# A change to a kernel

A Trainium2 kernel in raw Bass for eight cores. Each change is traced through the code before it is run; then its result is given, and at the end why.

## The inputs

From the reference program:

~~~python
D_MODEL = 1024
BATCH = 1
SEQ = 512
DEPTH = 1
BRANCH_WIDTH = D_MODEL // 2
A_DK = 64
A_DV = 2 * A_DK
A_HEADS = BRANCH_WIDTH // A_DV
A_QK = A_HEADS * 2 * A_DK
B_DK = 64
B_DV = 64
B_HEADS = BRANCH_WIDTH // B_DV
B_GROUPS = 2
B_HPG = B_HEADS // B_GROUPS
CMP_LEN = 32
CMP_STRIDE = 16
SLC_LEN = 64
SLC_TOPK = 16
WIN = 512
PHI_HIDDEN = 256
N_NSA_BRANCH = 3
C_WIDTH = BRANCH_WIDTH
C_WINDOWS = (2, 4, 8, 16)
C_GROUPS = len(C_WINDOWS)
C_GDIM = C_WIDTH // C_GROUPS
N_BRANCH = 3
Q_BLOCK = 128
EPS = 1e-6
NEG_INF = -1e30
BIG = 1e30
SPLIT_SIZES = (A_QK, A_QK, BRANCH_WIDTH, BRANCH_WIDTH,
               B_HEADS * B_DK, N_NSA_BRANCH * 2 * B_GROUPS * B_DK,
               B_HEADS * N_NSA_BRANCH, BRANCH_WIDTH,
               C_WIDTH, C_WIDTH,
               N_BRANCH * D_MODEL)
N_IN = sum(SPLIT_SIZES)
kernel_name = 'hybrid_diff_nsa_pool_block'
_drawn_inputs = setup_inputs
def setup_inputs(seed: int = 0) -> dict:
    key = jax.random.key(seed)
    ks = jax.random.split(key, 20)
    L, D = DEPTH, D_MODEL
    nrm = lambda k, shape, s: jax.random.normal(k, shape, jnp.float32) * s
    return {
        'x': nrm(ks[0], (BATCH, SEQ, D), 1.0),
        'norm_g': 1.0 + nrm(ks[1], (L, D), 0.1),
        'w_in': nrm(ks[2], (L, D, N_IN), D ** -0.5),
        'a_q_g': 1.0 + nrm(ks[3], (L, A_DK), 0.1),
        'a_k_g': 1.0 + nrm(ks[4], (L, A_DK), 0.1),
        'a_lam': nrm(ks[5], (L, 4, A_DK), 0.1),
        'a_subln_g': 1.0 + nrm(ks[6], (L, A_DV), 0.1),
        'b_q_g': 1.0 + nrm(ks[7], (L, B_DK), 0.1),
        'b_k_g': 1.0 + nrm(ks[8], (L, N_NSA_BRANCH, B_DK), 0.1),
        'b_cmp_pos': nrm(ks[9], (L, 2, CMP_LEN, B_DK), 0.1),
        'b_phi_w1': nrm(ks[10], (L, 2, CMP_LEN * B_DK, PHI_HIDDEN), (CMP_LEN * B_DK) ** -0.5),
        'b_phi_w2': nrm(ks[11], (L, 2, PHI_HIDDEN, B_DK), PHI_HIDDEN ** -0.5),
        'c_w': nrm(ks[12], (L, C_GROUPS, C_GDIM, C_GDIM), C_GDIM ** -0.5),
        'c_scale': 1.0 + nrm(ks[13], (L, C_WIDTH), 0.1),
        'w_branch': nrm(ks[14], (L, N_BRANCH, BRANCH_WIDTH, D), BRANCH_WIDTH ** -0.5),
        'w_out': nrm(ks[15], (L, D, D), D ** -0.5),
    }
def setup_inputs(seed=0):
    import zlib
    import numpy as np
    out = dict(_drawn_inputs(seed))
    spreads = {}
    factors = {'a_lam': 17.954, 'b_q_g': 8.0, 'b_k_g': 8.0, 'b_cmp_pos': 6.185, 'a_k_g': 2.889}
    for name, (base, spread) in spreads.items():
        noise = np.random.default_rng([zlib.crc32(name.encode()), seed]).standard_normal(out[name].shape)
        drawn = base * np.exp(spread * noise) if base else spread * noise
        out[name] = __import__('jax').numpy.asarray(drawn.astype(out[name].dtype))
    for name, factor in factors.items():
        out[name] = (out[name] * factor).astype(out[name].dtype)
    return out
~~~

## The kernel

This version passes the check below. Parts that the changes do not touch are left out, as marked.

~~~python
import math
from contextlib import ExitStack
import numpy as np
import concourse.bass as bass
from concourse import mybir
F32, F32R, BF16 = mybir.dt.float32, mybir.dt.float32r, mybir.dt.bfloat16
ALU, ACT, AX = mybir.AluOpType, mybir.ActivationFunctionType, mybir.AxisListType
P = 128
NCORES = 8
EPS, NEG = 1e-6, -1e30
G, HALO = 2, 16
# ... lines 12 to 43 stand in the diff
    AH = BW // (2 * DK)
    BH = BW // DK
    HPG = BH // G
    CP = SEQ // CMP_STRIDE
    NCMP = CP - 1
    CMP_LEN = 2 * CMP_STRIDE
    LP = CMP_LEN // 2
    HID, NH = 256, 2
    NG = 3 * HPG
# ... lines 53 to 59 stand in the diff
    steps = [s if len(s) > 1 else s + (0,) for s in steps]
    def chunk_of(name):
# ... lines 62 to 68 left out
    kv_tiles = [(c, t) for c in KV for t in range(2 if c == "cmp" else NT)]
    LAST = {"sw": 7, "cmp": 3, "ak": 7, "av": 7}
    k_tiles = [("sw", t) for t in range(NT)] + [("ak", t) for t in range(NT)]
# ... lines 72 to 77 left out
    TANHS = [s[1] for s in steps if s[0] == "drain" and s[1] in ("ag", "bg", "cg", "ph")]
    MGS = [s[1] for s in steps if s[0] == "drain" and s[1][:2] == "mg"]
    def drains_dve():
        for s in steps:
            if s[0] == "qn":
# ... lines 83 to 96 stand in the diff
    tr_jobs = [s for s in steps if s[0] in TR_KINDS]
    sc_jobs = [s for s in steps if s[0] in ("sc", "csc")]
# ... lines 99 to 105 left out
    with ctx:
        def sem(name):
            return ctx.enter_context(nc.semaphore(name))
        def sb(name, shape, dt, c=ctx):
            return c.enter_context(nc.sbuf_tensor(name, shape, dt))
        ring = sb("ring", [P, NSLOT, ITEM], F32)
        kv_hi, kv_lo = sb("kv_hi", [P, NUNIT, UNIT], F32R), sb("kv_lo", [P, NUNIT, UNIT], F32R)
        early = ExitStack()
        KB_hi, KB_lo = sb("KB_hi", [P, 2, SEQ], F32R, early), sb("KB_lo", [P, 2, SEQ], F32R, early)
        early.close()
        early = ExitStack()
        late = sb("late_sb", [P, 4 * P + 4 * Q], F32, early)
        pT, oC, oBg = (sb(n, [P, 4, Q], F32, early) for n in ("pT", "oC", "oBg"))
# ... lines 119 to 131 stand in the diff
        oB = sb("oB", [P, HPG, Q], F32)
        ident, identb, ones = sb("ident", [P, P], F32), sb("identb", [P, P], BF16), sb("ones", [P, P], F32)
# ... lines 134 to 146 stand in the diff
        T2 = sb("T2", [P, 2, G, SEQ], F32)
        X = sb("X", [P, LP, 2, G * CP], F32)
        early = ExitStack()
        WT = sb("WT", [P, AH, NT, Q], F32, early)
# ... lines 151 to 160 stand in the diff
        early = ExitStack()
        xr, y_, mT = sb("xr_sb", [P, BW], F32, early), sb("y_", [P, BW], F32, early), sb("mT", [P, NK, Q], F32, early)
        oA = sb("oA", [P, 4, Q], F32, early)
        early.close()
        hT_hi, hT_lo = sb("hT_hi", [P, NK, SEQ], F32R), sb("hT_lo", [P, NK, SEQ], F32R)
# ... lines 166 to 172 stand in the diff
        HTk = T2f[:, o_:o_ + NH * G * CP].rearrange("p (n r) -> p n r", n=NH)
        o_ += NH * G * CP
# ... lines 175 to 178 left out
        kcn = T2f[0:G * CP, o_:o_ + 2 * DK].rearrange("p (a d) -> p a d", a=2)
        o_ += 2 * DK
# ... lines 181 to 186 stand in the diff
        def col(a, n=1):
            return st[:, a:a + n]
# ... lines 189 to 192 left out
        rk = col(74, 32).rearrange("p (a h) -> p a h", a=4)
        PARTS = [(0, 1), (1, 2), (2, 4), (4, 6), (6, 8)]
        def part(k):
            return [i for i, (a, b) in enumerate(PARTS) if a <= k < b][0]
# ... lines 197 to 210 stand in the diff
        th_made, gated, mg_done, u_done, g3_tanh, g3_done, pT_done = (sem(n) for n in (
            "th_made", "gated", "mg_done", "u_done", "g3_tanh", "g3_done", "pT_done"))
        q_normed, lam_s, lam_e, fac_done = sem("q_normed"), sem("lam_s"), sem("lam_e"), sem("fac_done")
        scores, maxed, exped, scaled = sem("scores"), sem("maxed"), sem("exped"), sem("scaled")
        x_pad, x_made = sem("x_pad"), [sem("x_made_dve"), sem("x_made_pool")]
        kc_ss, kc_rs, kc_done, ptc_zero = sem("kc_ss"), sem("kc_rs"), sem("kc_done"), sem("ptc_zero")
        oa_done, merged, out_done = sem("oa_done"), sem("merged"), sem("out_done")
        dve_link, act_link, pool_link = sem("dve_link"), sem("act_link"), sem("pool_link")
# ... lines 219 to 234 left out
        def wait_made(eng, c):
            if c in SMALL:
                eng.wait_ge(small_made, SMALL.index(c) + 1)
            else:
                wait_own(eng, last_item(c))
# ... lines 240 to 262 left out
        def wait_unit_used(eng, u):
            c, k = SPLITS[u]
            if k == LAST[c]:
                eng.wait_ge(kv_made, kv_tiles.index((c, 1 if c == "cmp" else NT - 1)) + 1)
            else:
                eng.wait_ge(used_kv, len([1 for c_, k_ in SPLITS[:u + 1] if k_ != LAST[c_]]))
        def wait_kv_made(eng, c, t):
# ... lines 270 to 286 stand in the diff
        def wait_tr_free(eng, job):
            if tr_jobs.index(job):
                eng.wait_ge(tr_free, tr_jobs.index(job))
        def wait_tr_drained(eng, job):
            eng.wait_ge(tr_free, tr_jobs.index(job) + 1)
        def free_tr(ins):
            ins.then_inc(tr_free, 1)
        def wait_hi(eng, job):
            eng.wait_ge(tr_hi, hi_jobs.index(job) + 1)
# ... lines 296 to 299 left out
        def bc(v, shape):
            while len(v.shape) < len(shape):
                v = v.unsqueeze(len(v.shape))
            return v.broadcast_to(shape)
        def blocks_of(eng, c):
            for g in range(G):
                b = T2[:, c, g, :]
                src = bass.AP(b.tensor, b.offset, [list(b.ap[0]), [2, LP], [CMP_STRIDE, NCMP]])
                ins = eng.tensor_tensor(X[:, :, c, g * CP:g * CP + NCMP], src,
                                        bc(pos[:, c * LP:(c + 1) * LP], [P, LP, NCMP]), ALU.add)
            return ins
# ... lines 311 to 322 stand in the diff
                if n >= NSLOT:
                    was = STREAM[n - NSLOT]
                    c = chunk_of(was)
                    if c in KV:
                        sp.wait_ge(lo_done, unit(c, 4 * int(was.split(".")[1]) + 3) + 1)
                    else:
                        wait_own(sp, was)
                sp.dma_start(ring[:, n % NSLOT, :], wst[n]).then_inc(ring_in[n % NSLOT], 16)
# ... lines 331 to 336 left out
        def _(pool):
# ... lines 338 to 352 left out
            def power(dst, src, scale, add):
                link(pool.tensor_scalar(dst, src, scale, add, ALU.mult, ALU.add))
                return pool.tensor_tensor(dst, dst, half_pow[0:dst.shape[0], :].broadcast_to(list(dst.shape)), ALU.pow)
            for step in steps:
# ... lines 357 to 363 stand in the diff
                    link(pool.tensor_tensor(sqo[:, 0:2, :], sqo[:, 0:2, :], sqo[:, 2:4, :], ALU.add))
                    pool.tensor_tensor(sso[:, :], sqo[:, 0, :], sqo[:, 1, :], ALU.add)
# ... lines 366 to 372 left out
                    pool.sem_inc(ro_done, 1)
                elif kind == "sums":
# ... lines 375 to 384 stand in the diff
                        ins = power(dst, src, 1.0 / DK, e2[:, step[2]:step[2] + 1])
                    elif kind == "qs":
# ... lines 387 to 401 left out
                elif kind == "phi2":
                    pool.wait_ge(kc_ss, 1)
                    power(krs[0:G * CP, :], kss[0:G * CP, :], 1.0 / DK, EPS).then_inc(kc_rs, 1)
# ... lines 405 to 408 left out
                    pool.memset(PTc, 0.0).then_inc(ptc_zero, 1)
                    pool.wait_ge(ptc_zero, 1)
# ... lines 411 to 423 stand in the diff
                kind, a = step[0], step[1]
                if kind == "x":
                    if a == 0:
                        act.wait_ge(c_in, 16)
                    act.wait_ge(x_in[part(a)], 16)
                    act.activation(hT_hi[:, a, :], xall[:, a, :], ACT.Copy, scale=gcol[:, a:a + 1]).then_inc(hT_hi_done, 1)
                elif kind == "split":
                    u = unit(a, step[2])
                    name, raw = raw_of(a, step[2])
                    if a == "sw":
                        act.wait_ge(sw_in[part(step[2])], 16)
                    else:
                        wait_loaded(act, name)
                    if u >= NUNIT:
# ... lines 438 to 444 stand in the diff
                    act.activation(xall[:, 4 * a:4 * a + 4, :], xall[:, 4 * a:4 * a + 4, :], ACT.Square).then_inc(sqx_done, 1)
# ... lines 446 to 448 left out
                elif kind == "rrow":
                    wait_tr_made(act, step)
                    act.activation(rall[:, :], tr_bank, ACT.Copy).then_inc(tr_free, 1)
                    wait_tr_drained(act, step)
                    act.sem_inc(rrow_done, 1)
                elif kind == "kd":
                    t = step[2]
                    wait_kv_made(act, a, t)
# ... lines 457 to 484 stand in the diff
                        act.wait_ge(ss_done, j - 1)
                    act.activation(sqk[:, j % 2, 0:HB], own_bank("pva")[:, 0:HB], ACT.Square).then_inc(sq_done, 1)
                elif kind == "ktd":
# ... lines 488 to 490 left out
                    if a == "ak":
                        act.activation(KA_hi[:, :, t * P:(t + 1) * P], tr_bank.rearrange("p (b s) -> p b s", b=AH), ACT.Copy).then_inc(tr_hi, 1)
# ... lines 493 to 495 left out
                elif kind == "qtd":
# ... lines 497 to 499 left out
                    src = halves(tr_bank)
                    act.activation(four(Q_hi[0:Q, u0:u0 + 4, 0:Q]), src[0:Q], ACT.Copy)
                    act.activation(four(Q_hi[Q:2 * Q, u0:u0 + 4, Q:2 * Q]), src[Q:2 * Q], ACT.Copy).then_inc(tr_hi, 1)
                elif kind == "drain":
                    if a in ("ag", "bg", "cg"):
# ... lines 505 to 511 left out
                        act.activation(th[:, :], own_bank(a)[:, 0:HB], ACT.Tanh, scale=hro).then_inc(th_made, 1)
                    elif a == "ph":
# ... lines 514 to 517 left out
                        act.activation(th[:, :], own_bank(a)[:, 0:HB], ACT.Tanh, scale=0.5).then_inc(th_made, 1)
# ... lines 519 to 526 stand in the diff
                        act.wait_ge(ro_done, 1)
                        act.activation(G3[:, :, :].rearrange("p a j -> p (a j)"), own_bank(a)[:, 0:NG], ACT.Tanh, scale=hro).then_inc(g3_tanh, 1)
                    elif a == "cu":
                        wait_made(act, a)
                        act.activation(U[:, :], own_bank(a)[0:QH, :], ACT.Copy, scale=r80[0:QH, :]).then_inc(u_done, 1)
                    elif a == "pool":
                        wait_made(act, a)
                        act.activation(pT[:, :, :].rearrange("p g t -> p (g t)"), own_bank(a)[:, 0:4 * Q], ACT.Copy).then_inc(pT_done, 1)
# ... lines 535 to 564 left out
                elif kind == "gtr":
                    wait_tr_made(act, step)
                    src = halves(tr_bank)
# ... lines 568 to 580 left out
                elif kind == "htr":
                    wait_tr_made(act, step)
                    src = tr_bank[:, 0:NH * P].rearrange("p (n c r) -> p c n r", n=NH, c=2)
# ... lines 584 to 605 left out
        def _(dve):
# ... lines 607 to 609 left out
            for step in steps:
# ... lines 611 to 619 left out
                elif kind == "ssum":
# ... lines 621 to 624 left out
                    if a == 1:
# ... lines 626 to 632 stand in the diff
                    dve.tensor_copy(fold[0:Q, :], ident[0:Q, 0:Q])
# ... lines 634 to 668 left out
                elif kind in ("ks", "qs"):
                    job = ("k",) + step[1:] if kind == "ks" else step
                    j = sq_jobs.index(job)
                    nh = BH if a == "ak" else 4
                    dve.wait_ge(sq_done, j + 1)
                    if j >= 4:
                        dve.wait_ge(rk_done, j - 3)
                    dve.reduce_sum(ssk[:, j % 4, 0:nh], sqk[:, j % 2, 0:nh * DK].rearrange("p (h d) -> p h d", d=DK), AX.X).then_inc(ss_done, 1)
                elif kind == "kn":
# ... lines 678 to 696 stand in the diff
                    dve.wait_ge(rk_done, j + 1)
# ... lines 698 to 713 left out
                elif kind == "qtd":
                    wait_hi(dve, ("qtr", a))
                    u0 = 0 if a == "aq" else AH
                    src = halves(tr_bank)
# ... lines 718 to 732 left out
                elif kind == "drain":
# ... lines 734 to 738 left out
                    elif a[:2] == "pv":
                        wait_made(dve, a)
                        src = own_bank(a)[:, 0:HB].rearrange("p (a q) -> p a q", a=HPG)
# ... lines 742 to 753 left out
                elif kind == "mx":
                    n = pt_jobs.index(("pt", a))
                    dve.wait_ge(scores, sc_jobs.index(("sc", a)) + 1)
                    dve.tensor_reduce(negmax[:, n % 2:n % 2 + 1], PS[:, B_SC, :], AX.X, ALU.max, negate=True).then_inc(maxed, 1)
                elif kind == "ps":
# ... lines 759 to 763 left out
                    c = scl[:, n % 2:n % 2 + 1]
# ... lines 765 to 778 stand in the diff
                    link(dve.tensor_tensor(zag[:, :], zag[:, :], t, ALU.mult))
                    dve.sem_inc(oa_done, 1)
                elif kind == "cmpd":
                    wait_kv_made(dve, "cmp", a)
# ... lines 783 to 802 left out
                elif kind == "csc":
                    dve.wait_ge(scores, sc_jobs.index(step) + 1)
                    sc = PS[:, B_SC, 0:P].rearrange("p (a b) -> p a b", a=HPG)
# ... lines 806 to 829 left out
                    link(dve.scalar_tensor_tensor(y_[:, h], S[0][:, h], 1.0, half_bank("wb0", a), ALU.add, ALU.mult))
# ... lines 831 to 839 left out
                    dve.tensor_tensor(acc[:, h], half_bank("wo", a), xr[:, h], ALU.add).then_inc(out_done, 1)
        @block.tensor
        def _(pe):
# ... lines 843 to 845 left out
            def own_piece(name):
                c, i = chunk_of(name), int(name.split(".")[1])
                w = ring[:, slot_of(name), :]
                bank = own_bank(c)
# ... lines 850 to 926 left out
            def transposes(step, views):
                wait_tr_free(pe, step)
                for i, v in enumerate(views):
                    n = v.shape[0]
                    ins = pe.transpose(tr_bank[0:v.shape[1], i * n:(i + 1) * n], v, ident[0:n, 0:n])
                ins.then_inc(tr_made, 1)
            def blocks(z, n):
                return [z[:, i * P:(i + 1) * P] for i in range(n)]
            for step in steps:
                kind, a = step[0], step[1]
                if kind == "own":
# ... lines 938 to 944 stand in the diff
                            ins = pe.matmul(bank[rows_(g), 0:NG], ho[:, k, HALO:QH], bbg_w[:, k, g * NG:(g + 1) * NG], start=k == 0, stop=k == NK - 1)
                    ins.then_inc(small_made, 1)
                elif kind == "osum":
                    pe.wait_ge(sso_done, 1)
                    pe.matmul(tr_bank[:, 0:2], sso2[:, :], ones[:, 0:2], start=True, stop=True)
                    pe.matmul(tr_bank[0:QH, 2:4], sso[:, :], ones[:, 0:2], start=True, stop=True).then_inc(tr_made, 1)
                elif kind == "sums":
                    pe.wait_ge(ssum_done, 2)
# ... lines 953 to 960 left out
                elif kind == "kv":
                    k = step[2]
                    u = unit(a, k)
                    pe.wait_ge(lo_done, u + 1)
# ... lines 965 to 971 stand in the diff
                        ins = three(PS[:, t, :], s, m, k == 0, k == NK - 1)
                        if k == NK - 1:
                            ins.then_inc(kv_made, 1)
                    if k != NK - 1:
                        ins.then_inc(used_kv, 1)
                elif kind == "cmp":
                    u = unit("cmp", a)
                    pe.wait_ge(lo_done, u + 1)
                    for k in (2 * a, 2 * a + 1):
                        for c in range(2):
# ... lines 982 to 986 left out
                            if k == NK - 1:
                                ins.then_inc(kv_made, 1)
                    if a != 3:
                        ins.then_inc(used_kv, 1)
                elif kind == "ktr":
# ... lines 992 to 998 stand in the diff
                elif kind == "qtr":
                    pe.wait_ge(q_normed, [s[1] for s in steps if s[0] == "qn"].index(a) + 1)
# ... lines 1001 to 1036 left out
                elif kind == "pv":
                    bank = small_bank(f"pv{a}")
# ... lines 1039 to 1050 left out
                elif kind == "pva":
                    bank = small_bank("pva")
# ... lines 1053 to 1061 left out
                elif kind == "pool":
                    bank = small_bank("pool")
# ... lines 1064 to 1068 left out
                elif kind == "cw":
                    bank = small_bank("cw")
# ... lines 1071 to 1077 left out
                elif kind == "htr":
                    wait_drained(pe, "ph")
                    transposes(step, blocks(zh, 2))
# ... lines 1081 to 1087 stand in the diff
                        for n in range(NH):
                            ins = pe.matmul(tr_bank[:, (1 + g) * DK:(2 + g) * DK], HTv[:, n, g].rearrange("p r b -> p (r b)"), w2[:, 1, n, :],
# ... lines 1090 to 1100 left out
def kernel(x, norm_g, w_in, a_q_g, a_k_g, a_lam, a_subln_g, b_q_g, b_k_g, b_cmp_pos, b_phi_w1, b_phi_w2, c_w, c_scale,
           w_branch, w_out):
    from concourse.bass_utils import run_bass_kernel_spmd
    S, D = x.shape[1:]
    q, bw, dk = S // NCORES, D // 2, 64
    w, at, widths = w_in[0], 0, {}
    for n, size in (("aq", bw), ("ak", bw), ("av", bw), ("ag", bw), ("bq", bw), ("cmp", 4 * dk), ("sw", 8 * dk), ("bbg", 24),
                    ("bg", bw), ("cu", bw), ("cg", bw), ("mg0", D), ("mg1", D), ("mg2", D)):
        widths[n] = w[:, at:at + size]
# ... lines 1110 to 1113 left out
    bank = {n: by_k(widths[n], 8 if n == "cmp" else 4) for n in ("aq", "ak", "av", "ag", "bq", "cmp", "sw", "bg", "cu", "cg")}
    bank.update({f"mg{b}": by_k(widths[f"mg{b}"], 2) for b in range(3)})
    bank["ph"] = b_phi_w1[0].reshape(2, 4, 4, P, 256).transpose(1, 3, 2, 0, 4).reshape(4, P, ITEM)
    bank["wb0"], bank["wb2"] = by_k(w_branch[0, 0], 2), by_k(w_branch[0, 2], 2)
# ... lines 1118 to 1131 stand in the diff
        band = np.zeros((P, 4, q), np.float32)
        for g, n in enumerate(WINDOWS):
# ... lines 1134 to 1148 stand in the diff
    r = run_bass_kernel_spmd(nc, maps, core_ids=list(range(NCORES)))
    return np.concatenate([r.results[c]["out"] for c in range(NCORES)])[None]
~~~

## The check

Each version is built for the chip and then run in the instruction-level simulator with its race detector on. The run must end, and the outputs must be finite and agree with the reference within bounds. A version can fail by a data race, a semaphore race, a deadlock, NaN or inf, wrong values, a read of memory that it has not written, or a refusal by the build. The simulator fills memory that was never written with NaN and refuses most reads of bytes that still belong to an earlier tile.

## Change 1, to the kernel above

~~~diff
--- before.py
+++ after.py
@@ -12,32 +12,32 @@
 CMP_STRIDE = 16
 LAM_INIT = 0.8 - 0.6 * math.exp(-0.3 * 0)
 WINDOWS = (2, 4, 8, 16)
-STREAM = """sw.0 sw.1 bq.0 bq.1 ag.0 ag.1 aq.0 aq.1 cmp.0 bg.0 bg.1 ak.0 ph.0 ph.1 ph.2 ph.3 ak.1 cg.0 cg.1 cu.0 cu.1 av.0
-    mg0.0 mg0.1 mg0.2 mg0.3 mg1.0 mg1.1 av.1 mg1.2 mg1.3 mg2.0 mg2.1 mg2.2 mg2.3 wb2.0 wb2.1 wb1.0 wb1.1 wb0.0 wb0.1
-    wo.0 wo.1 wo.2 wo.3""".split()
+STREAM = """sw.0 sw.1 bq.0 bq.1 ag.0 ag.1 aq.0 aq.1 cmp.0 bg.0 bg.1 cg.0 ak.0 cg.1 mg0.0 mg0.1 mg0.2 ak.1 mg0.3 ph.0 ph.1 ph.2 ph.3
+    mg1.0 av.0 mg1.1 mg1.2 mg1.3 cu.0 av.1 cu.1 mg2.0 mg2.1 mg2.2 mg2.3 wb2.0 wb2.1 wb1.0 wb1.1 wb0.0 wb0.1 wo.0 wo.1 wo.2 wo.3""".split()
 ITEM = 2048
 SCHEDULE = """
-    x 0, split sw 0, x 1, split sw 1, x 2, split sw 2, x 3, split sw 3, kv sw 0, ownh, x 4, x 5, kv sw 1, x 6, x 7,
-    split sw 4, kv sw 2, osum, ssq 0, split sw 5, ssum 0, kv sw 3, own bq.0, ssq 1, split sw 6, consts, kv sw 4, ssum 1,
-    split sw 7, own bq.1, qs bq, kv sw 5, bbg, sums, qn bq, kv sw 6, own ag.0, drain bbg, gates, kv sw 7, own ag.1, drain ag,
-    rdiag, split cmp 0, split cmp 1, kd sw 0, ks sw 0, qtr bq, qtd bq, kd sw 1, ks sw 1, own aq.0, gate ag, kd sw 2, kn sw 0,
-    ks sw 2, kn sw 1, kd sw 3, ks sw 3, own aq.1, rrow, qs aq, ktr sw 0, ktd sw 0, kn sw 2, kn sw 3, cmp 0, split cmp 2, qn aq,
-    ktr sw 1, ktd sw 1, own bg.0, cmp 1, split cmp 3, sc 4, mx 4, qtr aq, qtd aq, own bg.1, cmp 2, split ak 0, ps 4, drain bg,
-    pt 4, sc 5, mx 5, ptd 4, cmp 3, split ak 1, ps 5, gate bg, kv ak 0, split ak 2, cmpd 0, cmpd 1, pt 5, ptd 5, sc 6, mx 6, kv ak 1, split ak 3,
-    xb 0, xb 1, ps 6, gtr bg, pt 6, ptd 6, sc 7, mx 7, kv ak 2, split ak 4, ps 7, own ph.0, kv ak 3, pt 7, ptd 7, split ak 5, sc 8, mx 8, own ph.1, pv 0, kv ak 4,
-    split ak 6, ps 8, drain pv0, pt 8, ptd 8, sc 9, mx 9, own ph.2, kv ak 5, split ak 7, ps 9, pt 9, ptd 9, own ph.3, drain ph, sc 10, mx 10,
-    kv ak 6, split av 0, ps 10, htr, pt 10, ptd 10, sc 11, mx 11, late, own cg.0, kv ak 7, split av 1, ps 11, phi2, kd ak 0, ks ak 0,
-    own cg.1, drain cg, kctr, pt 11, ptd 11, kd ak 1, kn ak 0, ks ak 1, gate cg, own cu.0, kd ak 2, kn ak 1, ks ak 2, pv 1, csc,
-    kd ak 3, kn ak 2, ks ak 3, drain pv1, cps, split av 2, ktr ak 0, ktd ak 0, own cu.1, ktr ak 1, ktd ak 1, kn ak 3, drain cu, cpt, split av 3,
-    kv av 0, gtr cg, pv 2, drain pv2, own mg0.0, split av 4, kv av 1, ktr ak 2, ktd ak 2, pool, drain pool,
-    own mg0.1, split av 5, kv av 2, ktr ak 3, ktd ak 3, own mg0.2, split av 6, kv av 3, sc 0, mx 0, own mg0.3, drain mg0, ps 0, split av 7,
-    kv av 4, pt 0, ptd 0, sc 1, mx 1, cw, drain cw, own mg1.0, ps 1, kv av 5, pt 1, ptd 1, sc 2, mx 2, own mg1.1, own mg1.2, ps 2,
-    kv av 6, pt 2, ptd 2, sc 3, mx 3, own mg1.3, drain mg1, own mg2.0, ps 3, kv av 7, pt 3, ptd 3, kd av 0, kd av 1, kd av 2, kd av 3,
-    own mg2.1, own mg2.2, own mg2.3, drain mg2, own wb2.0, own wb2.1, merge 2, pva, own wb1.0, oa, own wb1.1, merge 1, otr, otd,
+    x 0, split sw 0, x 1, split sw 1, x 2, split sw 2, x 3, split sw 3, kv sw 0, x 4, x 5, split sw 4, kv sw 1, x 6, x 7, split sw 5,
+    kv sw 2, ssq 0, ssum 0, split sw 6, kv sw 3, ssq 1, ssum 1, ownh, split sw 7, kv sw 4, consts, kv sw 5, own bq.0, sums, osum,
+    kv sw 6, own bq.1, qs bq, kv sw 7, bbg, rdiag, qn bq, drain bbg, own ag.0, qtr bq, kd sw 0, ks sw 0, qtd bq, gates, own ag.1,
+    kd sw 1, ks sw 1, kn sw 0, drain ag, split cmp 0, kd sw 2, ks sw 2, kn sw 1, own aq.0, kd sw 3, ks sw 3, gate ag, ktr sw 0, ktd sw 0,
+    kn sw 2, own aq.1, split cmp 1, kn sw 3, qs aq, cmp 0, ktr sw 1, ktd sw 1, qn aq, rrow, split cmp 2, cmp 1, own bg.0, split cmp 3,
+    sc 4, mx 4, cmp 2, split ak 0, own bg.1, drain bg, ps 4, qtr aq, qtd aq, cmp 3, split ak 1, gate bg, own cg.0, pt 4, ptd 4, sc 5, mx 5,
+    cmpd 0, cmpd 1, kv ak 0, split ak 2, ps 5, own cg.1, drain cg, pt 5, ptd 5, sc 6, mx 6, xb 0, xb 1, gate cg, kv ak 1, split ak 3,
+    ps 6, own mg0.0, pt 6, ptd 6, sc 7, mx 7, gtr bg, kv ak 2, split ak 4, ps 7, own mg0.1, own mg0.2, pt 7, ptd 7, sc 8, mx 8,
+    kv ak 3, split ak 5, ps 8, own mg0.3, drain mg0, pv 0, drain pv0, own ph.0, pt 8, ptd 8, sc 9, mx 9, kv ak 4, split ak 6, ps 9,
+    own ph.1, pt 9, ptd 9, sc 10, mx 10, kv ak 5, split ak 7, ps 10, own ph.2, pt 10, ptd 10, sc 11, mx 11, late, kv ak 6, split av 0,
+    ps 11, own ph.3, drain ph, own mg1.0, pt 11, ptd 11, kv ak 7, split av 1, htr, kd ak 0, ks ak 0, own mg1.1, kd ak 1, ks ak 1, phi2,
+    kd ak 2, kn ak 0, ks ak 2, pv 1, drain pv1, kd ak 3, kn ak 1, ks ak 3, kctr, own mg1.2, split av 2, kv av 0, kn ak 2, ktr ak 0, ktd ak 0,
+    csc, split av 3, cps, kn ak 3, kv av 1, ktr ak 1, ktd ak 1, own mg1.3, drain mg1, cpt, split av 4, kv av 2, ktr ak 2, ktd ak 2,
+    own cu.0, pv 2, drain pv2, split av 5, kv av 3, ktr ak 3, ktd ak 3, own cu.1, drain cu, split av 6, kv av 4, sc 0, mx 0, gtr cg, pool,
+    drain pool, split av 7, kv av 5, ps 0, pt 0, ptd 0, sc 1, mx 1, cw, drain cw, own mg2.0, kv av 6, ps 1, pt 1, ptd 1, sc 2, mx 2,
+    own mg2.1, kv av 7, ps 2, pt 2, ptd 2, sc 3, mx 3, kd av 0, kd av 1, kd av 2, kd av 3, own mg2.2, ps 3, own mg2.3, drain mg2, pt 3, ptd 3,
+    own wb2.0, pva, own wb2.1, oas, merge 2, oan, own wb1.0, own wb1.1, otr, otd, merge 1,
     own wb0.0, merge0 0, own wb0.1, mtr 0, merge0 1, own wo.0, own wo.1, mtr 1, own wo.2, final 0, own wo.3, final 1
 """
-def hybrid_trunk(nc, xT, wst, consts_in, xoT, rows_in, bbg_in, w2_in, late_in, xr_in, out):
-    D, SEQ = xT.shape
+NCONST = 8 + 1 + 32 + 4
+def hybrid_trunk(nc, xc, wst, misc_in, late_in, xr_in, out):
+    D, SEQ = xc.shape[1] // 512 * 128, 512
     NT, NK, Q, DK = SEQ // P, D // P, out.shape[0], 64
     QH = Q + HALO
     BW = D // 2
@@ -53,7 +53,7 @@
     HB = BW // 2
     NSLOT, NUNIT = 7, 4
     UNIT = 512
-    xT_k = xT.rearrange("(k p) t -> p k t", p=P)
+    NROWS = 12 * DK
     def parse(text):
         return tuple(int(w) if w.isdigit() else w for w in text.split())
     steps = [parse(t) for t in SCHEDULE.split(",")]
@@ -83,14 +83,14 @@
                 yield s[1]
             elif s[0] == "drain" and s[1] in ("ph", "cw", "pv0", "pv1", "pv2"):
                 yield s[1]
-            elif s[0] == "oa":
+            elif s[0] == "oan":
                 yield "pva"
             elif s[0] == "merge":
                 yield f"wb{s[1]}"
             elif s[0] == "merge0" and s[1] == 1:
                 yield "wb0"
     DVE_DRAINED = list(drains_dve())
-    sq_jobs = [("k",) + s[1:] if s[0] == "ks" else s for s in steps if s[0] in ("ks", "qs", "oa")]
+    sq_jobs = [("k",) + s[1:] if s[0] == "ks" else s for s in steps if s[0] in ("ks", "qs", "oas")]
     assert [j[1:] for j in sq_jobs if j[0] == "k"] == [s[1:] for s in steps if s[0] == "kd" and s[1] != "av"]
     assert [s[1:] for s in steps if s[0] == "kn"] == k_tiles
     TR_KINDS = ("osum", "sums", "rrow", "ktr", "qtr", "pt", "gtr", "otr", "htr", "phi2", "kctr", "cpt", "mtr")
@@ -119,13 +119,16 @@
         acc = sb("acc", [P, BW], F32, early)
         early.close()
         sb("all_of_KB", [P, 4 * SEQ], F32)
+        early = ExitStack()
+        kn = sb("kn", [P, NT * BW], F32, early)
+        early.close()
         vA, vB = sb("vA", [P, NT, BW], F32), sb("vB", [P, NT, 2, P], F32)
         Q_hi, Q_lo = sb("Q_hi", [P, AH + HPG, P], F32R), sb("Q_lo", [P, AH + HPG, P], F32R)
         ho = sb("ho", [P, NK, QH], F32)
         Pr = sb("Pr", [P, 2, SEQ], F32)
-        kn, sqk = sb("kn", [P, 2 * BW], F32), sb("sqk", [P, 2, BW], F32)
+        sqk = sb("sqk", [P, 2, BW], F32)
         rall = sb("rall", [P, SEQ], F32)
-        S_0 = sb("S_0", [P, BW], F32)
+        S = [sb(f"S_{b}", [P, BW], F32) for b in range(3)]
         U = sb("U", [QH, BW], F32)
         zqa, zqb, zag, zbg, zcg, th = (sb(n, [P, HB], F32) for n in ("zqa", "zqb", "zag", "zbg", "zcg", "th"))
         gBT, gCT = (sb(n, [P, 4, Q], F32) for n in ("gBT", "gCT"))
@@ -134,13 +137,12 @@
         fold = sb("fold", [P, Q], F32)
         mask, cmask = sb("mask", [P, SEQ], BF16), sb("cmask", [P, CP], BF16)
         kgain, again, subln = sb("kgain", [P, 3, DK], F32), sb("again", [P, DK], F32), sb("subln", [P, 2 * DK], F32)
-        cin = sb("cin", [P, NK + 1 + 2 * LP + 4], F32)
         G3 = sb("G3", [P, HPG, 3], F32)
         st = sb("st", [P, 112], F32)
         half_pow = sb("half_pow", [P, 1], F32)
         warm = sb("warm", [P, 1], F32)
-        w2 = sb("w2_sb", [P, 2, NH, DK], F32)
         KC_hi, KC_lo = sb("KC_hi", [P, CP], F32R), sb("KC_lo", [P, CP], F32R)
+        cin = sb("cin", [P, NCONST], F32)
         early = ExitStack()
         xall = sb("xall", [P, NK, SEQ], F32, early)
         early.close()
@@ -151,10 +153,9 @@
         early.close()
         PT = sb("PT", [P, NT, HPG, P], F32)
         early = ExitStack()
-        rows = sb("rows_all", [P, rows_in.shape[0]], F32, early)
+        misc = sb("misc_sb", [P, misc_in.shape[1]], F32, early)
         iota_k, iota_c = sb("iota_k", [P, SEQ], F32, early), sb("iota_c", [P, CP], F32, early)
-        xoh, sqo = sb("xoh", [P, NK, QH], F32, early), sb("sqo", [P, NK, QH], F32, early)
-        bbg_w = sb("bbg_w", [P, NK, 2 * NG], F32, early)
+        sqo = sb("sqo", [P, NK, QH], F32, early)
         sso, sso2 = sb("sso", [P, QH], F32, early), sb("sso2", [P, 2 * Q], F32, early)
         early.close()
         KA_hi, KA_lo = sb("KA_hi", [P, AH, SEQ], F32R), sb("KA_lo", [P, AH, SEQ], F32R)
@@ -166,7 +167,6 @@
         PS = ctx.enter_context(nc.psum_tensor("PS", [P, 8, 512], F32))
         B_OWN, B_SC, B_TR = 4, 6, 7
         oT = [oA, oBg, oC]
-        S = [S_0] + [vB[:, :, :, :].rearrange("p t b n -> p (t b n)")[:, b * BW:(b + 1) * BW] for b in range(2)]
         T2f = T2[:, :, :, :].rearrange("p c g s -> p (c g s)")
         zh = T2f[:, 0:HID]
         o_ = HID
@@ -181,6 +181,10 @@
         PTc = T2f[:, o_:o_ + HPG * P].rearrange("p (a q) -> p a q", a=HPG)
         o_ += HPG * P
         Pc = T2f[:, o_:o_ + P]
+        m_ = [0, NK * QH, NK * QH + NK * 2 * NG, NK * QH + NK * 2 * NG + NROWS, misc_in.shape[1]]
+        xoh, bbg_w, rows, w2 = (misc[:, a:b] for a, b in zip(m_, m_[1:]))
+        xoh, bbg_w = xoh.rearrange("p (k t) -> p k t", k=NK), bbg_w.rearrange("p (k n) -> p k n", k=NK)
+        w2 = w2.rearrange("p (c n d) -> p c n d", c=2, n=NH)
         diag = Pr[:, 0, :].rearrange("p (t s) -> p t s", t=NT)
         gcol, qp, pos, cs = cin[:, 0:NK], cin[:, NK:NK + 1], cin[:, NK + 1:NK + 1 + 2 * LP], cin[:, NK + 1 + 2 * LP:]
         cw, band = late[:, 0:4 * P], late[:, 4 * P:4 * P + 4 * Q]
@@ -197,14 +201,14 @@
         x_in = [sem(f"x_in{i}") for i in range(len(PARTS))]
         sw_in = [sem(f"sw_in{i}") for i in range(len(PARTS))]
         ring_in = [sem(f"ring_in{i}") for i in range(NSLOT)]
-        c_in, xo_in, rows_done, bbg_done, w2_done, late_done, xr_done, stored = (sem(n) for n in (
-            "c_in", "xo_in", "rows_done", "bbg_done", "w2_done", "late_done", "xr_done", "stored"))
+        c_in = sem("c_in")
+        misc_done, late_done, xr_done, stored = sem("misc_done"), sem("late_done"), sem("xr_done"), sem("stored")
         pool_consts, pool_first, dve_consts = sem("pool_consts"), sem("pool_first"), sem("dve_consts")
         hT_hi_done, hT_lo_done, hi_done, lo_done, used_kv = (sem(n) for n in ("hT_hi_done", "hT_lo_done", "hi_done", "lo_done", "used_kv"))
         ho_done, sqo_done, sso_done, mo_done, ro_done = (sem(n) for n in ("ho_done", "sqo_done", "sso_done", "mo_done", "ro_done"))
         sqx_done, ssum_done, mt_done, rt_done, diag_done, rrow_done = (sem(n) for n in (
             "sqx_done", "ssum_done", "mt_done", "rt_done", "diag_done", "rrow_done"))
-        kv_made, kn_done, va_done, t2_half, t2_done = (sem(n) for n in ("kv_made", "kn_done", "va_done", "t2_half", "t2_done"))
+        kv_made, k_copied, kn_done, va_done, t2_half, t2_done = (sem(n) for n in ("kv_made", "k_copied", "kn_done", "va_done", "t2_half", "t2_done"))
         sq_done, ss_done, rk_done = sem("sq_done"), sem("ss_done"), sem("rk_done")
         tr_made, tr_hi, tr_free = sem("tr_made"), sem("tr_hi"), sem("tr_free")
         used_own, small_made, dve_drained = sem("used_own"), sem("small_made"), sem("dve_drained")
@@ -270,17 +274,19 @@
             eng.wait_ge(kv_made, kv_tiles.index((c, t)) + 1)
         def wait_kn(eng, c, t):
             eng.wait_ge(kn_done, k_tiles.index((c, t)) + 1)
+        def wait_copied(eng, c, t):
+            eng.wait_ge(k_copied, k_tiles.index((c, t)) + 1)
+        def kn_of(c, t):
+            n = BW if c == "ak" else HB
+            return kn[:, t * n:(t + 1) * n]
         KV_ALL = len(kv_tiles)
         def wait_bank_free(eng, c, t):
-            if c == "cmp":
-                wait_kn(eng, "sw", t)
+            if c == "cmp" or (c == "ak" and t >= 2):
+                wait_copied(eng, "sw", t)
             elif c == "ak":
-                if t < 2:
-                    eng.wait_ge(t2_half, t + 1)
-                else:
-                    wait_kn(eng, "sw", t)
+                eng.wait_ge(t2_half, t + 1)
             elif c == "av":
-                wait_kn(eng, "ak", t)
+                wait_copied(eng, "ak", t)
         tr_bank = PS[:, B_TR, :]
         def wait_tr_made(eng, job):
             eng.wait_ge(tr_made, tr_jobs.index(job) + 1)
@@ -311,12 +317,22 @@
         block = ctx.enter_context(nc.Block())
         @block.sync
         def _(sp):
-            for i, (a, b) in enumerate(PARTS):
-                sp.dma_start(xall[:, a:b, :], xT_k[:, a:b, :]).then_inc(x_in[i], 16)
-            for i, (a, b) in enumerate(PARTS):
-                if i >= 3:
-                    r = slice((a % 4) * UNIT, (a % 4 + b - a) * UNIT)
-                    sp.dma_start(ring[:, 1, r], wst[1, :, r]).then_inc(sw_in[i], 16)
+            def x_part(i):
+                a, b = PARTS[i]
+                sp.dma_start(xall[:, a:b, :].rearrange("p k t -> p (k t)"), xc[:, NCONST + a * SEQ:NCONST + b * SEQ]).then_inc(x_in[i], 16)
+            def sw_part(i):
+                a, b = PARTS[i]
+                r = slice((a % 4) * UNIT, (a % 4 + b - a) * UNIT)
+                sp.dma_start(ring[:, a // 4, r], wst[a // 4, :, r]).then_inc(sw_in[i], 16)
+            x_part(0)
+            x_part(1)
+            x_part(2)
+            sw_part(2)
+            x_part(3)
+            sw_part(3)
+            x_part(4)
+            sw_part(4)
+            sp.dma_start(misc[:, :], misc_in).then_inc(misc_done, 16)
             for n, name in enumerate(STREAM):
                 if n < 2:
                     continue
@@ -357,7 +373,7 @@
                 kind, a = step[0], step[1]
                 if kind == "ownh":
                     pool.wait_ge(c_in, 16)
-                    pool.wait_ge(xo_in, 16)
+                    pool.wait_ge(misc_done, 16)
                     pool.tensor_tensor(ho[:, :, :], xoh[:, :, :], bc(gcol, [P, NK, QH]), ALU.mult).then_inc(ho_done, 1)
                     pool.wait_ge(sqo_done, 1)
                     link(pool.tensor_tensor(sqo[:, 0:4, :], sqo[:, 0:4, :], sqo[:, 4:8, :], ALU.add))
@@ -375,10 +391,10 @@
                     pool.wait_ge(mt_done, 1)
                     pool.tensor_tensor(rt, mt, half_pow[:, :].broadcast_to([P, NT]), ALU.pow).then_inc(rt_done, 1)
                     pool.wait_ge(rt_done, 1)
-                elif kind in ("ks", "qs", "oa"):
+                elif kind in ("ks", "qs", "oas"):
                     j = sq_jobs.index(("k",) + step[1:] if kind == "ks" else step)
                     pool.wait_ge(ss_done, j + 1)
-                    n = {"ks": BH if a == "ak" else 2 * G, "qs": 4, "oa": 2}[kind]
+                    n = {"ks": BH if a == "ak" else 2 * G, "qs": 4, "oas": 2}[kind]
                     src, dst = ssk[:, j % 4, 0:n], rk[:, j % 4, 0:n]
                     if kind == "ks":
                         pool.wait_ge(mt_done, 1)
@@ -411,13 +427,9 @@
         @block.scalar
         def _(act):
             link = linker(act, act_link)
-            act.dma_start(cin[:, :], consts_in).then_inc(c_in, 16)
-            for i, (a, b) in enumerate(PARTS[:3]):
+            act.dma_start(cin[:, :], xc[:, 0:NCONST]).then_inc(c_in, 16)
+            for i, (a, b) in enumerate(PARTS[:2]):
                 act.dma_start(ring[:, 0, a * UNIT:b * UNIT], wst[0, :, a * UNIT:b * UNIT]).then_inc(sw_in[i], 16)
-            act.dma_start(xoh[:, :, :].rearrange("p k t -> p (k t)"), xoT).then_inc(xo_in, 16)
-            act.dma_start(rows[:, :], bass.AP(rows_in.tensor, rows_in.offset, [[0, P], [1, rows_in.shape[0]]])).then_inc(rows_done, 16)
-            act.dma_start(bbg_w[:, :, :].rearrange("p k n -> p (k n)"), bbg_in).then_inc(bbg_done, 16)
-            act.dma_start(w2[:, :, :, :].rearrange("p c n d -> p (c n d)"), w2_in).then_inc(w2_done, 16)
             act.wait_ge(pool_first, 1)
             link(act.activation(warm[:, :], warm[:, :], ACT.Exp))
             for step in steps:
@@ -438,7 +450,7 @@
                         wait_unit_used(act, u - NUNIT)
                     act.activation(kv_hi[:, u % NUNIT, :], raw, ACT.Copy).then_inc(hi_done, 1)
                 elif kind == "ownh":
-                    act.wait_ge(xo_in, 16)
+                    act.wait_ge(misc_done, 16)
                     act.activation(sqo[:, :, :], xoh[:, :, :], ACT.Square).then_inc(sqo_done, 1)
                 elif kind == "ssq":
                     act.wait_ge(hT_lo_done, 4 * a + 4)
@@ -457,28 +469,32 @@
                     bank = PS[:, t, :]
                     act.wait_ge(rt_done, 1)
                     if a == "av":
+                        wait_tr_made(act, ("ktr", "ak", NT - 1))
                         if t == NT - 1:
                             act.dma_start(xr[:, :], xr_in).then_inc(xr_done, 16)
                         act.activation(vA[:, t, :], bank, ACT.Copy, scale=rt[:, t:t + 1]).then_inc(va_done, 1)
                         continue
                     j = sq_jobs.index(("k",) + step[1:])
                     parts = bank.rearrange("p (b v n) -> p b v n", b=2, v=2)
+                    k_ = kn_of(a, t)
                     if a == "sw":
                         act.activation(vB[:, t, :, :], parts[:, :, 1, :], ACT.Copy, scale=rt[:, t:t + 1])
+                        ins = act.activation(k_.rearrange("p (b n) -> p b n", b=2), parts[:, :, 0, :], ACT.Copy)
+                    else:
+                        wait_tr_made(act, ("ktr", "sw", 1))
+                        ins = act.activation(k_, bank, ACT.Copy)
+                    ins.then_inc(k_copied, 1)
+                    wait_copied(act, a, t)
                     if j >= 2:
                         act.wait_ge(ss_done, j - 1)
-                    if a == "ak":
-                        act.activation(sqk[:, j % 2, :], bank, ACT.Square).then_inc(sq_done, 1)
-                    else:
-                        act.activation(sqk[:, j % 2, 0:2 * P].rearrange("p (b n) -> p b n", b=2), parts[:, :, 0, :],
-                                       ACT.Square).then_inc(sq_done, 1)
+                    act.activation(sqk[:, j % 2, 0:k_.shape[1]], k_, ACT.Square).then_inc(sq_done, 1)
                 elif kind == "qs":
                     wait_made(act, a)
                     j = sq_jobs.index(step)
                     if j >= 2:
                         act.wait_ge(ss_done, j - 1)
                     act.activation(sqk[:, j % 2, 0:HB], own_bank(a)[:, 0:HB], ACT.Square).then_inc(sq_done, 1)
-                elif kind == "oa":
+                elif kind == "oas":
                     wait_made(act, "pva")
                     j = sq_jobs.index(step)
                     if j >= 2:
@@ -519,8 +535,6 @@
                     elif a in MGS:
                         b = int(a[2])
                         wait_made(act, a)
-                        if b:
-                            wait_made(act, "pv1")
                         act.activation(S[b][:, :], own_bank(a), ACT.Tanh, scale=hro).then_inc(mg_done, 1)
                     elif a == "bbg":
                         wait_made(act, a)
@@ -626,7 +640,7 @@
                         link(dve.tensor_tensor(rall[:, :], xall[:, 0, :], xall[:, 4, :], ALU.add))
                     dve.sem_inc(ssum_done, 1)
                 elif kind == "consts":
-                    dve.wait_ge(rows_done, 16)
+                    dve.wait_ge(misc_done, 16)
                     dve.wait_ge(c_in, 16)
                     dve.wait_ge(pool_consts, 1)
                     dve.tensor_copy(identb[:, :], ident[:, :])
@@ -678,19 +692,14 @@
                     t = step[2]
                     j = sq_jobs.index(("k",) + step[1:])
                     dve.wait_ge(rk_done, j + 1)
-                    bank = PS[:, t, :]
-                    if a == "ak":
-                        wait_tr_made(dve, ("ktr", "sw", 1) if t < 2 else ("ktr", "ak", t - 2))
-                        dve.tensor_tensor(kn[:, (t % 2) * BW:(t % 2 + 1) * BW].rearrange("p (h d) -> p h d", d=DK),
-                                          bank.rearrange("p (h d) -> p h d", d=DK),
-                                          bc(rk[:, j % 4, :], [P, BH, DK]), ALU.mult).then_inc(kn_done, 1)
-                    else:
-                        v = kn[:, t * 2 * P:(t + 1) * 2 * P].rearrange("p (b g d) -> p b g d", b=2, d=DK)
-                        src = bank.rearrange("p (b v g d) -> p b v g d", b=2, v=2, d=DK)
-                        for b in range(2):
-                            ins = dve.tensor_tensor(v[:, b], src[:, b, 0], bc(rk[:, j % 4, b * G:(b + 1) * G], [P, G, DK]), ALU.mult)
+                    nh = BH if a == "ak" else 4
+                    v = kn_of(a, t).rearrange("p (h d) -> p h d", d=DK)
+                    ins = dve.tensor_tensor(v, v, bc(rk[:, j % 4, 0:nh], [P, nh, DK]), ALU.mult)
+                    if a == "sw":
                         link(ins)
-                        dve.tensor_tensor(v, v, kgain[:, 1:3, :].unsqueeze(2).broadcast_to([P, 2, G, DK]), ALU.mult).then_inc(kn_done, 1)
+                        v = kn_of(a, t).rearrange("p (b g d) -> p b g d", b=2, d=DK)
+                        ins = dve.tensor_tensor(v, v, kgain[:, 1:3, :].unsqueeze(2).broadcast_to([P, 2, G, DK]), ALU.mult)
+                    ins.then_inc(kn_done, 1)
                 elif kind == "qn":
                     j = sq_jobs.index(("qs", a))
                     z = (zqa if a == "aq" else zqb)[:, :].rearrange("p (h d) -> p h d", d=DK)
@@ -765,14 +774,16 @@
                     dve.wait_ge(exped, sc_jobs.index(("sc", a)) + 1)
                     link(dve.reciprocal(c, rowsum[:, n % 2:n % 2 + 1]))
                     dve.tensor_scalar(Pr[:, n % 2, :], Pr[:, n % 2, :], c, f, ALU.mult, ALU.mult).then_inc(scaled, 1)
-                elif kind == "oa":
+                elif kind == "oas":
                     j = sq_jobs.index(step)
                     dve.wait_ge(sq_done, j + 1)
                     dve.wait_ge(rk_done, j - 3)
                     dve.reduce_sum(ssk[:, j % 4, 0:2], sqk[:, j % 2, 0:HB].rearrange("p (h d) -> p h d", h=2), AX.X).then_inc(ss_done, 1)
+                elif kind == "oan":
+                    j = sq_jobs.index(("oas", 0))
                     dve.wait_ge(rk_done, j + 1)
-                    t = kn[:, 0:HB]
-                    wait_tr_made(dve, ("ktr", "ak", NT - 1))
+                    t = y_[:, 0:HB]
+                    dve.wait_ge(kv_made, KV_ALL)
                     link(dve.tensor_tensor(t.rearrange("p (h d) -> p h d", h=2), own_bank("pva")[:, 0:HB].rearrange("p (h d) -> p h d", h=2),
                                            bc(rk[:, j % 4, 0:2], [P, 2, 2 * DK]), ALU.mult))
                     dve.sem_inc(dve_drained, 1)
@@ -938,7 +949,7 @@
                     own_piece(a)
                 elif kind == "bbg":
                     bank = small_bank("bbg")
-                    pe.wait_ge(bbg_done, 16)
+                    pe.wait_ge(misc_done, 16)
                     pe.wait_ge(ho_done, 1)
                     for k in range(NK):
                         for g in range(G):
@@ -965,7 +976,7 @@
                     if a == "sw":
                         pe.wait_ge(hT_lo_done, k + 1)
                     m = (kv_hi[:, u % NUNIT, :], kv_lo[:, u % NUNIT, :])
-                    for t in range(NT):
+                    for t in (2, 3, 0, 1) if a == "ak" and k == 0 else range(NT):
                         if k == 0:
                             wait_bank_free(pe, a, t)
                         s = [h[:, k, t * P:(t + 1) * P] for h in (hT_hi, hT_lo)]
@@ -992,7 +1003,7 @@
                     t = step[2]
                     if a == "ak":
                         wait_kn(pe, "ak", t)
-                        transposes(step, blocks(kn[:, (t % 2) * BW:(t % 2 + 1) * BW], 4))
+                        transposes(step, blocks(kn_of("ak", t), 4))
                     else:
                         wait_kn(pe, "sw", 2 * t + 1)
                         transposes(step, blocks(kn[:, t * BW:(t + 1) * BW], 4))
@@ -1081,7 +1092,7 @@
                 elif kind == "phi2":
                     wait_tr_drained(pe, ("htr", 0))
                     wait_tr_free(pe, step)
-                    pe.wait_ge(w2_done, 16)
+                    pe.wait_ge(misc_done, 16)
                     for n in range(NH):
                         pe.matmul(tr_bank[0:G * CP, 0:DK], HTk[:, n, :], w2[:, 0, n, :], start=n == 0, stop=n == NH - 1)
                     for g in range(G):
@@ -1118,14 +1129,13 @@
     bank["wb1"] = by_k(pairs(w_branch[0, 1].T).T, 2)
     bank["wo"] = w_out[0].reshape(2, 4, P, D).transpose(1, 2, 0, 3).reshape(4, P, ITEM)
     wst = np.stack([bank[n.split(".")[0]][int(n.split(".")[1])] for n in STREAM])
-    xT = np.ascontiguousarray(x[0].T)
+    def columns(v):
+        return v.reshape(D // P, P, -1).transpose(1, 0, 2).reshape(P, -1)
+    xT = x[0].T
     padded = np.concatenate([np.zeros((D, HALO), x.dtype), xT], axis=1)
-    shared = {
-        "xT": xT, "wst": np.ascontiguousarray(wst),
-        "rows": np.concatenate([v.reshape(-1) for v in (a_q_g, a_k_g, b_q_g, b_k_g, a_subln_g, a_lam)]),
-        "bbg": np.ascontiguousarray(widths["bbg"].reshape(D // P, P, 24).transpose(1, 0, 2).reshape(P, -1)),
-        "w2": np.ascontiguousarray(b_phi_w2[0].reshape(2, 2, P, dk).transpose(2, 0, 1, 3).reshape(P, -1)),
-    }
+    rows = np.concatenate([v.reshape(-1) for v in (a_q_g, a_k_g, b_q_g, b_k_g, a_subln_g, a_lam)])
+    w2 = b_phi_w2[0].reshape(2, 2, P, dk).transpose(2, 0, 1, 3).reshape(P, -1)
+    wst = np.ascontiguousarray(wst)
     maps = []
     for c in range(NCORES):
         t = np.arange(c * q, (c + 1) * q)
@@ -1134,15 +1144,16 @@
             for i in range(q):
                 band[HALO + i - n + 1:HALO + i + 1, g, i] = 1.0 / min(t[i] + 1, n)
                 band[HALO + i, g, i] -= 1.0
-        maps.append({**shared,
-                     "consts": np.concatenate([norm_g[0].reshape(D // P, P).T, np.tile(t, 2)[:, None],
-                                               b_cmp_pos[0].reshape(2, -1, P).transpose(2, 0, 1).reshape(P, -1),
-                                               c_scale[0].reshape(-1, P).T], axis=1).astype(np.float32),
-                     "xoT": np.ascontiguousarray(padded[:, c * q:c * q + q + HALO].reshape(D // P, P, -1).transpose(1, 0, 2).reshape(P, -1)),
+        maps.append({"xc": np.concatenate([norm_g[0].reshape(D // P, P).T, np.tile(t, 2)[:, None],
+                                           b_cmp_pos[0].reshape(2, -1, P).transpose(2, 0, 1).reshape(P, -1),
+                                           c_scale[0].reshape(-1, P).T, columns(xT)], axis=1).astype(np.float32),
+                     "wst": wst,
+                     "misc": np.concatenate([columns(padded[:, c * q:c * q + q + HALO]), columns(widths["bbg"]),
+                                             np.broadcast_to(rows, (P, rows.size)), w2], axis=1),
                      "late": np.concatenate([c_w[0].transpose(1, 0, 2).reshape(P, -1), band.reshape(P, -1)], axis=1),
                      "xr": np.ascontiguousarray(x[0, c * q:(c + 1) * q].reshape(q, 2, bw).transpose(1, 0, 2).reshape(P, bw))})
     nc = bass.Bass("TRN2", target_bir_lowering=False)
-    names = ["xT", "wst", "consts", "xoT", "rows", "bbg", "w2", "late", "xr"]
+    names = ["xc", "wst", "misc", "late", "xr"]
     args = [nc.dram_tensor(n, list(maps[0][n].shape), F32, kind="ExternalInput").ap() for n in names]
     args.append(nc.dram_tensor("out", [q, D], F32, kind="ExternalOutput").ap())
     hybrid_trunk(nc, *args)
~~~

### Trace

1. Hunks, in order.
- STREAM and SCHEDULE: reordered. This affects the order of ring slots, own banks 4 and 5, the transpose bank 7 and `tr_jobs`. Notably, `osum` stood before `sums` and now follows it. `oa` becomes `oas` and `oan`.
- Signature: inputs are merged into `xc` and `misc_in`. `NCONST` and `NROWS` are new.
- Allocation: `kn` becomes [P, 2048] under `vA`. `S` is three own tensors. `cin` moves. `xoh`, `bbg_w`, `rows` and `w2` become views of `misc`, under `KA_hi`.
- Semaphores: `misc_done` replaces four, and `k_copied` is new.
- `wait_bank_free` now uses `wait_copied`. The sync queue loads x and sw parts and misc; the scalar queue loads cin and sw parts 0 and 1.
- ACT `kd` copies K to `kn` and squares from there. DVE `kn` scales in place. `oan` uses `y_` as scratch.
- The mg drain drops its pv1 wait. PE waits on `misc_done`, and `kv ak 0` visits t in order 2, 3, 0, 1.
- Host: packing of `xc` and `misc`.

2. Packing. `xc` holds 8 + 1 + 32 + 4 = 45 = NCONST columns, then 8·512 = 4096. D = (4141 // 512)·128 = 1024, correct. `misc`: 8·80 = 640, 8·24 = 192, rows 64+64+64+192+128+256 = 768 = 12·64, and w2 2·2·64 = 256, total 1856. The view bounds are 0, 640, 832, 1600, 1856, which agree.

3. First loads. PARTS are (0,1), (1,2), (2,4), (4,6), (6,8). ACT loads sw parts 0 and 1; SP loads `sw_part(2)` into slot 0 and parts 3 and 4 into slot 1. Each `sw_in[i]` gets exactly 16. `r` for part 2 is 1024 to 2048 and for part 4 is 1024 to 2048 of slot 1. All of the two items is covered.

4. Does the new `kn` collide with `vA`? `kn` is 2048 floats, and `vA` is 4·512 = 2048 at the same address. The sw tiles use floats 0 to 1023. The first ak copy waits `wait_tr_made(act, ("ktr", "sw", 1))`, and PE matmuls complete in program order, so both sw transposes have been read. The `vA` write waits on ktr ak 3, after all ak transposes. The ACT square of tile t is before DVE `kn` through `sq_done`, `ss_done`, `rk_done`. Closed.

5. `w2` at 1600 to 1855 of the early region is inside `KA_hi` (2048 floats). Its reader is PE `phi2`. The first KA write is ACT `ktd ak 0`, after tr_made of `ktr ak 0`, which PE issues after `phi2`. The x-halo, bbg and consts readers come much earlier. The early tensors total 1856+512+32+640+80+128 = 3248 floats, against 4096 for KA_hi plus KA_lo. Closed. Space: `S` adds 4096 bytes, the old `kn` frees 4096 and `w2` frees 1024.

6. Bank freeing. `k_copied` counts sw 0..3 as 1..4 and ak 0..3 as 5..8, in `kd` order, which the assert fixes. The `vB` copy precedes the counted copy on ACT, a strict FIFO. `kv av 0` waits for 5 to 8, and `kd ak 3` needs `ss_done` from ks ak 1, earlier in the schedule. `kv ak 0` waits for `t2_half`, and `cmpd 0`, `cmpd 1` now stand before it. No cycle appears.

7. rk slots. Jobs: bq 0, sw 1 to 4, aq 5, ak 6 to 9, oas 10. The slot of job j is rewritten at j+4. `qn bq` is before `ks sw 3`; `kn sw 0` is before `qs aq`; `qn aq` is before `ks ak 3`; `kn ak 0` is before `oas`. Closed for these.

8. Own banks, if successive chunks alternate over two banks (the body of `own_bank` is left out): mg2 on one, wb2 on the other, pva on mg2's, wb1 on wb2's. `merge 2` precedes wb1 and `oan` precedes wb0. `drains_dve` yields wb2 and then pva, as DVE increments them. The scratch `y_` in `oan` waits `kv_made` for KV_ALL, so hT is no longer read by PE. Lines of `merge` are left out; the printed `merge0` uses `y_` only later.

9. Transpose bank 7, first jobs. The new order is `own bq.0, sums, osum, kv sw 6`, so `tr_jobs.index` gives sums 0 and osum 1. In the old text, osum was 0 and sums 1. Does the second job wait for the drain of the first? The PE branch for osum is printed in full:
`pe.wait_ge(sso_done, 1)`
`pe.matmul(tr_bank[:, 0:2], sso2[:, :], ones[:, 0:2], start=True, stop=True)`
`pe.matmul(tr_bank[0:QH, 2:4], ...).then_inc(tr_made, 1)`
There is no `wait_tr_free(pe, step)`. As job 0 it needed none, because `wait_tr_free` does nothing for index 0. As job 1 it needs `tr_free >= 1`, and nothing requests it.

10. Could `sso_done` supply that order? It guards the `sso`/`sso2` sums, which Pool builds in `ownh` from `sqo`. Pool reaches `ownh` before `split sw 7`, well before `sums`; its printed inputs are `c_in`, `misc_done` and `sqo_done`. The line that increments it is left out, but the data does not depend on the drain of `sums`. PE stands in program order with `sums` directly followed by `osum`, and no wait for `mt_done` or `rt_done` is printed between them.

11. Trip by hand. PE runs `sums` after `ssum_done >= 2`, writes its results into bank 7 (it is in TR_KINDS) and raises `tr_made` to 1. The drain on another engine starts after that value and later raises `mt_done` and `tr_free`. PE meanwhile passes `sso_done >= 1`, already true or independent, and writes columns 0:2 on all partitions and 2:4 on 80 partitions, in the same bank. No chain orders the drain's read before this write. The Trainium skill's PSUM page states that a TensorE write beside another engine's read in one bank and quadrant is a collision, whatever the columns, so disjoint columns would not help. The body of `sums` (953 to 960) is left out; for the order to hold it would have to end with a wait for its own drain, which is not the pattern of the printed jobs.

12. Remaining places. `rrow` follows ktr sw 1 and precedes `sc 4` and `mx 4`, so `diag` in `Pr` is consumed in time. The dropped pv1 wait belonged to `S[1]`, `S[2]` inside `vB`; they are separate now. `pv 0` is before `pt 8` on PE, so PT is not rewritten early. ph, htr and phi2 keep their order against `xb`.

13. Weighing. The memory overlays, counters and packing close. The swap of `sums` and `osum` leaves bank 7 written by PE while the drain of `sums` reads it, independent of data and met early. Overwritten means would also give wrong values, but the detector should report the unordered accesses first. The forecast is a data race on the transpose bank.

Verdict before the run: it fails with a data race (chance of passing: 9 in 100).

### Result

The version failed with a data race.

~~~text
PsumBankConflict: PSUM bank conflict (core 0): DVE READ(PS) and the earlier PE WRITE(PS) both use PSUM bank 7, partitions 0-31, and nothing orders them: the earlier instruction is PE instruction #86 and engine DVE is only synchronized with PE instructions through #84.
Prior Instruction I-1143 :  PE Matmult out=[dt.float32@PS_set+3586:[[4096, 80], [1, 2]]] in=[dt.float32@ones_set:[[128, 128], [1, 2]], dt.float32@sso_set:[[80, 128], [1, 80]]] start_tensor_calc=True stop_tensor_calc=True tile_size=(128, 128) tile_position=(0, 0)  update:S[tr_made]++1
Current Instruction I-694 : DVE TensorScalarPtr out=[dt.float32@st_set+6:[[112, 128], [1, 4]]] in=[dt.float32@PS_set+3584:[[4096, 128], [2, 4]], 0.0009765625, 0.000001] op0=AluOpType.mult reverse0=False op1=AluOpType.add reverse1=False apply_transpose=False is_tensor_scalar_addr=False is_scalar_tensor_tensor=False is_tensor_tensor_scan=False negate_second_output=False  update:S[dve_link]++1
~~~

## Trying a fix

Steps 9 to 11 found this. PE instruction #86, I-1143, is the second `osum` matmul; DVE's I-694 is the `sums` read of bank 7, synchronized only through #84. A repair can supply `wait_tr_free` in `osum`; swapping the schedule back would undo the change's order. The other printed jobs wait.

~~~diff
--- before.py
+++ after.py
@@ -957,4 +957,5 @@
                     ins.then_inc(small_made, 1)
                 elif kind == "osum":
+                    wait_tr_free(pe, step)
                     pe.wait_ge(sso_done, 1)
                     pe.matmul(tr_bank[:, 0:2], sso2[:, :], ones[:, 0:2], start=True, stop=True)
~~~

With `osum` at index 1, PE now waits for `tr_free` to reach 1, the count that the drain of `sums` gives, before either matmul writes bank 7. That drain stands earlier than the `osum` drain in every engine's step order and needs nothing from `osum`, so no cycle appears. No space or count changes. The remaining risk is a second fault in left-out lines, such as a drain tied to the old order, or in the merge and bank order later on. Chance of passing: 79 in 100.

The patched version passed the check.

The run confirms that the wait ends the report and that the build, the deadlock check and the values hold; the patched version was not run on a chip. The patch cures the fault and keeps the order `sums, osum`. It gives up the overlap of the `osum` matmuls with the drain of `sums`. The forecast's account of both drains rests on left-out lines. The printed code shows no other place to mend.

## Why change 1 failed

The deciding rule comes from the message and the PSUM page: PE and DVE must not touch one bank and quadrant unordered. Before the change, `osum` was job 0 of `tr_jobs`, so its branch had no earlier tenant of the bank to wait for. A chip could be harmed too: a collision if they overlap, or `osum` values read in place of those of `sums` if PE wins (not run).

The trace in hindsight. The forecast was right, and by the true cause. Step 9 decided it, and steps 10 and 11 followed it to the unordered read and write.

Step 6 credits the assert with too much: the printed asserts tie the `kd` order to the `ks` order and the `kn` order to `k_tiles`, but neither ties `kd` to `k_tiles`. The counts 1 to 8 hold because the schedule text lists the `kd` steps in that order.

Steps 10 and 11 rested in part on left-out lines, the increment of `sso_done` and the body of `sums`. The message settles the latter as far as it matters: nothing orders DVE's read with the `osum` write. Step 8 rested on an assumed alternation of own banks, and step 12 on unprinted bodies for `xb` and PT. The pass of the patched version, with only this wait added, shows no fault there in the simulator.

To carry over. When a schedule edit reorders jobs that share one PSUM bank, check every job that ceases to be first: its writes must be ordered after the previous job's drain, by a wait in its branch or by another chain, since a branch written as job 0 may have no such wait.
